# A change to a kernel

A Trainium2 kernel in raw Bass. Each change is traced through the code before it is run; then its result is given, and at the end why.

## The inputs

From the reference program:

~~~python
D_MODEL = 1024
BATCH = 1
SEQ = 256
DEPTH = 1
CHUNK = 64
CONV_A_GROUPS = 8
CONV_A_GROUP_DIM = D_MODEL // 16
CONV_A_DIM = CONV_A_GROUPS * CONV_A_GROUP_DIM
CONV_A_WIDTH = 3
DN_HEADS = 4
DN_HEAD_DIM = D_MODEL // 8
DN_DIM = DN_HEADS * DN_HEAD_DIM
DN_CONV_WIDTH = 4
MIX_DIM = CONV_A_DIM + DN_DIM
IN_PROJ_DIM = 3 * CONV_A_DIM + 4 * DN_DIM + 2 * DN_HEADS
N_GROUPS = 4
EXPERTS_PER_GROUP = 8
N_EXPERTS = N_GROUPS * EXPERTS_PER_GROUP
TOP_K = 2
EXPERT_FF = D_MODEL // 2
MOE_BLOCK = 128
EPS = 1e-6
DEPTH_2 = 2
N_EVEN = (DEPTH_2 + 1) // 2
N_ODD = DEPTH_2 // 2
RET_HEADS = 4
RET_DV = D_MODEL // 2 // RET_HEADS
RET_DK = RET_DV
ROPE_BASE = 10000.0
GLA_HEADS = 4
GLA_DV = D_MODEL // 2 // GLA_HEADS
GLA_DK = GLA_DV // 2
GLA_RANK = 16
GLA_TAU = 16.0
AB_IN = sum(AB_SIZES)
HGRN_DK = 128
HGRN_HEADS = D_MODEL // HGRN_DK
HGRN_DV = D_MODEL // HGRN_HEADS
C_IN = 4 * D_MODEL
D_FF = ((8 * D_MODEL // 3 + 255) // 256) * 256
N_EXPERTS_2 = 8
_drawn_inputs = setup_inputs
def setup_inputs(seed=0):
    out = dict(first_inputs(seed))
    for name, value in second_inputs(seed + 1).items():
        if name != "x":
            out[name + "_2"] = value
    return out
def setup_inputs(seed=0):
    import zlib
    import numpy as np
    out = dict(_drawn_inputs(seed))
    spreads = {}
    factors = {'norm_mix_g_2': 2.91,
     'norm_ffn_g_2': 9.13,
     'final_norm_g_2': 8.076,
     'gla_b_a2_2': 4.074,
     'ret_norm_g_2': 22.853,
     'gla_norm_g_2': 8.0,
     'hgrn_lb_logits_2': 8.0,
     'hgrn_norm_g_2': 30.417}
    for name, (base, spread) in spreads.items():
        noise = np.random.default_rng([zlib.crc32(name.encode()), seed]).standard_normal(out[name].shape)
        drawn = base * np.exp(spread * noise) if base else spread * noise
        out[name] = __import__('jax').numpy.asarray(drawn.astype(out[name].dtype))
    for name, factor in factors.items():
        out[name] = (out[name] * factor).astype(out[name].dtype)
    return out
~~~

## The kernel

This version passes the check below. Parts that the changes do not touch are left out, as marked.

~~~python
from contextlib import ExitStack
import concourse.bass as bass
from concourse import mybir
import numpy as np
F32 = mybir.dt.float32
F32R = mybir.dt.float32r
I32 = mybir.dt.int32
ALU = mybir.AluOpType
ACT = mybir.ActivationFunctionType
AX_X = mybir.AxisListType.X
EXP_LN = "natural_log_exp_and_others"
P = 128
# ... lines 13 to 16 left out
CH = 64
NCH = T // CH
H4 = 4
HC = H4 * T
# ... lines 21 to 102 left out
    def at(self, what):
        return self.sem, self.known[self.label, what] if self.known else 1
    def last(self, back=0):
        return self.sem, self.n - back
def program(nc, known, A):
    found = {}
    ctx = ExitStack()
    with ctx:
# ... lines 111 to 116 left out
        def two_views(name, shape, cuts):
            with ExitStack() as parts:
                rounded = [parts.enter_context(nc.sbuf_tensor(f"{name}_r{n}", [P, size], F32R))
# ... lines 120 to 130 left out
        arena, arena_r = two_views("arena", [P, ARENA], ARENA_CUTS)
# ... lines 132 to 137 left out
        before = consts[:, C_BEFORE:C_BEFORE + P]
# ... lines 139 to 175 left out
        S = {s: steps(f"{s}_scalar") for s in stages}
# ... lines 177 to 199 left out
        TWO = [("bqk", cols(ab_in, 2048)), ("bv", cols(ab_in, 2560)), ("aq", cols(ab_in, 0)),
               ("ak", cols(ab_in, 512)), ("bg", cols(ab_in, 3072)), ("av", cols(ab_in, 1024)),
               ("ag", cols(ab_in, 1536)), ("out2_0", cols(ab_out, 0)), ("out2_1", cols(ab_out, 512))]
# ... lines 203 to 245 left out
        def _(sp):
# ... lines 247 to 324 left out
            for slot in (1, 2, 3, 5, 6, 4, 0):
                sp.wait_ge(*piece_used(last_in("two", slot) if slot < DENSE_SLOTS else "hg1"))
# ... lines 327 to 383 left out
        def normed(dve, st, after=lambda r: None):
# ... lines 385 to 430 left out
        def weights_hi_of(act, st, part, name, quarters, before=None):
# ... lines 432 to 449 left out
        LO_VECTOR = {"mix2": ("bv", "aq", "ak", "bg", "av", "ag"),
                     "hgrn": ("hq0", "hi0", "hg0", "hf1", "hq1", "hi1", "hg1")}
# ... lines 452 to 511 left out
        class ProjectionFill:
            def __init__(self, proj, name):
                self.proj, self.name, self.done = proj, name, 0
            def fill(self, n):
                for _ in range(n):
                    if self.done < 4:
                        self.proj(self.name, (self.done,))
                        self.done += 1
        class OutProjection:
# ... lines 521 to 533 left out
            def fill(self, n):
                for _ in range(n):
                    if self.done == 8:
                        return
                    if self.done == 0:
                        for w in self.waits:
                            self.pe.wait_ge(*w)
                    if self.done % 4 == 0:
                        _, landed_sem, value = piece(self.part, f"{self.tag}_{self.done // 4}")
                        self.pe.wait_ge(landed_sem, value)
                    self.block(self.done, self.early, True)
                    self.done += 1
            def finish(self, ready, following):
                self.fill(8)
# ... lines 548 to 558 left out
        PROJ2 = ["bqk", "bv", "aq", "ak", "bg", "av", "ag", "out2_0", "out2_1"]
# ... lines 560 to 592 left out
        def mixer1_tensor(pe):
# ... lines 594 to 610 left out
            def proj(name, quarters=range(4)):
                project(pe, st, "one", name, free_by(st, PROJ1, name, lambda n, half: [s.at(f"{n}_{half}")]),
                        quarters)
            proj("k")
# ... lines 615 to 626 left out
            for name in ("v", "a_h", "a_c"):
                proj(name)
# ... lines 629 to 637 left out
            proj("a_b", (0, 1))
# ... lines 639 to 646 left out
            proj("a_b", (2, 3))
# ... lines 648 to 660 left out
            proj("z", (0, 1))
# ... lines 662 to 667 left out
            proj("z", (2, 3))
# ... lines 669 to 732 left out
            for c in range(NCH):
                t, off = c // 2, (c % 2) * CH
                if c:
# ... lines 736 to 741 left out
                    out.fill(1)
                    pe.wait_ge(*v.at(f"vn{c}"))
                if c < NCH - 1:
# ... lines 745 to 759 left out
            out.fill(2)
# ... lines 761 to 767 left out
        def mixer1_scalar(act):
# ... lines 769 to 789 left out
            def keep(name, out, func=ACT.Copy, rounded=0):
                b0 = 2 * (PROJ1.index(name) % 2)
                for half in range(2):
                    if half >= rounded:
                        round_next(act, st, "one", PROJ1, name, half)
                    act.wait_ge(*e.at(f"{name}_{half}"))
                    nc.scalar.activation(out(half), bank(b0 + half).rearrange("p (b t) -> p b t", t=T),
                                         func).then_inc(*s.step())
                    s.name(f"{name}_{half}")
# ... lines 799 to 801 left out
            for n, w in enumerate("qkv"):
                keep(w, lambda half: m1_convin[:, 4 * n + 2 * half:4 * n + 2 * half + 2, 3:3 + T])
                if n == 0:
                    gates()
            keep("a_h", lambda half: m1_ahx[:, 2 * half:2 * half + 2, 2:2 + T])
# ... lines 807 to 825 left out
            keep("a_c", lambda half: two(m1_ac, half))
# ... lines 827 to 832 left out
            keep("a_b", lambda half: two(m1_ab, half))
# ... lines 834 to 842 left out
            keep("z", lambda half: two(m1_sz, half), ACT.Silu)
# ... lines 844 to 858 left out
            act.wait_ge(*e.at(f"o{NCH - 1}"))
# ... lines 860 to 884 left out
        def mixer1_vector(dve):
# ... lines 886 to 1038 left out
            for c in range(NCH):
# ... lines 1040 to 1046 left out
                if c < NCH - 1:
# ... lines 1048 to 1089 left out
        class Moe:
            def __init__(self, name, st, part, per, slots, experts, units, groups, gain, router, cell, tables):
# ... lines 1092 to 1098 left out
                self.slot, self.gate = (carve(tables + n * NT * self.width, NT * self.width)
# ... lines 1100 to 1197 left out
        def route_vector(dve, m):
# ... lines 1199 to 1258 left out
            do(nc.vector.memset(m.gate, 0.0))
# ... lines 1260 to 1264 left out
            if g:
                do(nc.vector.tensor_copy(m.by_pass(m.gate), gt.unsqueeze(2).to_broadcast(every)))
# ... lines 1267 to 1286 left out
            else:
# ... lines 1288 to 1306 left out
                for t in range(NT):
# ... lines 1308 to 1311 left out
                    do(nc.vector.tensor_copy(m.by_pass(m.gate)[:, t], inner.unsqueeze(1).to_broadcast([P, m.passes, n])))
# ... lines 1313 to 1453 left out
        def moe_vector(dve, m):
# ... lines 1455 to 1463 left out
            def share(i):
                for t in range(NT):
                    for x in range(per):
                        col = bass.ds(i * per + x, 1)
                        ins = nc.vector.tensor_scalar(pick_block(x_share, t, x, P), consts[:, C_IOTA:C_IOTA + C],
                                                      m.slot[:, t, col], m.gate[:, t, col], ALU.is_equal, ALU.mult)
# ... lines 1470 to 1712 left out
        def moe2_vector(dve):
# ... lines 1714 to 1721 left out
            def share(i):
                C = C2 if isinstance(i, int) and i == LOOP_FROM else slots_of(i - 1)
                dve.wait_ge(sem_["shareT_done"], i + 1)
                for t in range(NT):
                    ins = nc.vector.tensor_scalar(x_share[:, t * P:t * P + C], consts[:, C_IOTA:C_IOTA + C],
                                                  m.slot[:, t, column(i)], m.gate[:, t, column(i)],
# ... lines 1728 to 1785 left out
        class Gated:
            def __init__(self, st, tag, nb, q, k, g, v, gate, y, gain):
                self.st, self.tag, self.nb = st, tag, nb
                self.q, self.k, self.g, self.v, self.gate, self.y, self.gain = q, k, g, v, gate, y, gain
# ... lines 1790 to 1882 left out
            if n == 0:
                chunks = x.g.rearrange("p (b i) -> p b i", i=CH)
                nc.vector.tensor_tensor(x.kl.rearrange("p (b i) -> p b i", i=CH),
                                        chunks[:, :, CH - 1:CH].to_broadcast([P, x.N // CH, CH]), chunks,
                                        ALU.subtract).then_inc(*v.step())
                v.name(tag + "last")
                between()
                return
            size = LEVELS[n - 1]
            w = x.w[n % 2]
            k, q = x.decayed(n)
            dve.wait_ge(*s.at(f"{tag}w{n}"))
            if x.padded or n >= 2:
                dve.wait_ge(*e.at(f"{tag}r{n - 1 if x.padded else n - 2}"))
            if x.padded:
                masked_queries(dve, x, w, q, lambda ap: newer(ap, size))
            else:
                nc.vector.tensor_tensor(newer(q, size), newer(x.q, size), newer(w, size), ALU.mult).then_inc(*v.step())
            nc.vector.tensor_tensor(older(k, size), older(x.k, size), older(w, size), ALU.mult).then_inc(*v.step())
            v.name(f"{tag}z{n}")
            take_scores(dve, x, n - 1)
            between()
            if n == 1:
                dve.wait_ge(*s.at(tag + "el"))
                nc.vector.tensor_tensor(x.kl, x.k, x.kl, ALU.mult).then_inc(*v.step())
                v.name(tag + "kl")
            elif n == 2:
                dve.wait_ge(*s.at(tag + "eg"))
                nc.vector.tensor_copy(c_decay[:, 0:4 * x.nb], x.eg[:, CH - 1::CH]).then_inc(*v.step())
                if x.padded:
                    masked_queries(dve, x, x.eg, x.qd, lambda ap: ap)
                else:
                    dve.wait_ge(*v.last())
                    nc.vector.tensor_tensor(x.qd, x.q, x.eg, ALU.mult).then_inc(*v.step())
                v.name(tag + "qd")
            elif n == NL:
                take_scores(dve, x, NL)
        def take_scores(dve, x, n):
            e, v = E[x.st], V[x.st]
            b0 = bank_of(f"r{n}")
            dve.wait_ge(*e.at(f"{x.tag}r{n}"))
            if n == 0:
                nc.vector.tensor_tensor(blocks(c_AT), blocks(bank(b0, 2)), spread(eye), ALU.mult).then_inc(*v.step())
            else:
                dve.wait_ge(*v.at(f"{x.tag}taken{n - 1}"))
                size = LEVELS[n - 1]
                mask = newer(level_mask(n - 1), size).bitcast(I32).unsqueeze(1)\
                    .to_broadcast([P, 8, P // (2 * size), size])
                at, new = (newer(ap, size).rearrange("p (n b) i -> p n b i", n=8) for ap in (c_AT, bank(b0, 2)))
                nc.vector.copy_predicated(at, mask, new).then_inc(*v.step())
            v.name(f"{x.tag}taken{n}")
        def k_rows(pe, x, k, b0=4):
            e = E[x.st]
            for b in range(x.N // 512):
                for j in range(4):
                    mm = nc.tensor.transpose(bank(b0 + b)[:, j * P:(j + 1) * P],
                                             k[:, b * 512 + j * P:b * 512 + (j + 1) * P], eye)
                mm.then_inc(*e.step())
                e.name(f"{x.tag}kr{b}")
        def by_time(ap, t):
# ... lines 1943 to 1949 stand in the diff
            pe.wait_ge(*v.at(tag + "qd"))
            def value(h, t):
                return x.v[:, t * 512 + h * P:t * 512 + (h + 1) * P]
            def add_to_state(c):
                t = c // 2
                if c >= 2:
                    pe.wait_ge(*v.at(f"{tag}S{c - 2}"))
                for h in range(H4):
                    kd = x.keys(c_kd[c % 2], h)[:, t * P:(t + 1) * P]
                    mm = nc.tensor.matmul(bank(4 + c % 2)[:, h * P:(h + 1) * P], kd, value(h, t),
                                          start=True, stop=True)
                mm.then_inc(*e.step())
                e.name(f"{tag}Sp{c}")
            def sums(t):
                pe.wait_ge(*s.at(f"{tag}osq{t}"))
                mm = nc.tensor.matmul(bank_heads(5 - t), ones[:, :], by_time(c_AT, t), start=True, stop=True)
                mm.then_inc(*e.step())
                e.name(f"{tag}osum{t}")
            if x.g is not None:
                pe.wait_ge(*v.at(f"{tag}taken{NL - 1}"))
            add_to_state(0)
            for c in range(NCH):
# ... lines 1972 to 1979 stand in the diff
                    pe.wait_ge(*v.at(f"{tag}taken{NL}"))
                for h in range(H4):
                    o = bank(6 + t)[:, h * P + off:h * P + off + CH]
                    if c:
                        nc.tensor.matmul(o, c_S[(c - 1) % 2][:, h * P:(h + 1) * P],
                                         x.head(x.qd, h)[:, c * CH:(c + 1) * CH], start=True, stop=False)
                    mm = nc.tensor.matmul(o, value(h, t), inst(c_AT, h, t)[:, off:off + CH],
                                          start=(c == 0), stop=True)
                mm.then_inc(*e.step())
# ... lines 1989 to 1996 stand in the diff
            for c in range(NCH - 1):
                between(c)
                dve.wait_ge(*e.at(f"{tag}Sp{c}"))
                if c:
                    dve.wait_ge(*v.at(f"{tag}S{c - 1}"))
                if c > 1:
                    dve.wait_ge(*e.at(f"{tag}o{c - 1}"))
                for h in range(H4):
                    hs = slice(h * P, (h + 1) * P)
                    if c == 0:
                        nc.vector.tensor_copy(c_S[0][:, hs], bank(4)[:, hs]).then_inc(*v.step())
                    else:
                        nc.vector.scalar_tensor_tensor(c_S[c % 2][:, hs], c_S[(c - 1) % 2][:, hs], decay(h, c),
                                                       bank(4 + c % 2)[:, hs], ALU.mult, ALU.add)\
                            .then_inc(*v.step())
                v.name(f"{tag}S{c}")
            if meanwhile:
                meanwhile()
            for t in range(NT):
                y = by_time(x.y, t)
                dve.wait_ge(*s.at(f"{tag}orstd{t}"))
                nc.vector.scalar_tensor_tensor(y, bank_heads(6 + t), x.gain, by_time(c_AT, t), ALU.mult, ALU.mult)\
                    .then_inc(*v.step())
                dve.wait_ge(*v.last())
                dve.wait_ge(*s.at(tag + "gate"))
                nc.vector.tensor_tensor(y, y, by_time(x.gate, t), ALU.mult).then_inc(*v.step())
            v.name(tag + "y")
        def attend_scalar(act, x):
            e, s, tag = E[x.st], S[x.st], x.tag
            for t in range(NT):
                at = by_time(c_AT, t)
                act.wait_ge(*e.at(f"{tag}o{2 * t + 1}"))
                nc.scalar.activation(at, bank_heads(6 + t), ACT.Square).then_inc(*s.step())
                s.name(f"{tag}osq{t}")
                act.wait_ge(*e.at(f"{tag}osum{t}"))
                nc.scalar.activation(at, bank_heads(5 - t), ACT.Ln, bias=eps_col, scale=1.0 / P).then_inc(*s.step())
                act.wait_ge(*s.last())
                nc.scalar.activation(at, at, ACT.Exp, scale=-0.5).then_inc(*s.step())
                s.name(f"{tag}orstd{t}")
        def keep_banks(act, st, name, names, base, out, func=ACT.Copy, scale=1.0, parts=range(2)):
            e, s = E[st], S[st]
            b0 = 2 * ((base + names.index(name)) % 2)
            for half in parts:
                round_next(act, st, "two", names, name, half)
                act.wait_ge(*e.at(f"{name}_{half}"))
                nc.scalar.activation(out(half), bank(b0 + half), func, scale=scale).then_inc(*s.step())
                s.name(f"{name}_{half}")
        def halves(ap):
            return lambda half: ap[:, half * 512:(half + 1) * 512]
        B2 = len(PROJ1)
        a_q, a_k, a_v, a_gate, b_v, b_gate = (carve(tail_at + HC * n, HC) for n in range(6))
        b_q, b_k, b_g = (carve(tail_at + HC * 6 + 512 * n, 512) for n in range(3))
        a_cos, a_sin = (carve(tail_at + HC * 6 + 1536 + T * n, T) for n in range(2))
        a_ang, a_turn = (carve(tail_at + HC * 8 + T * n, T) for n in (1, 2))
        b_low = carve(tail_at + HC * 9, T)
        GLA = Gated("mix2", "b", 2, b_q, b_k, b_g, b_v, b_gate, y_cat[:, HC:2 * HC], param("gla_g"))
        RET = Gated("mix2", "a", 4, a_q, a_k, None, a_v, a_gate, y_cat[:, 0:HC], param("ret_g"))
        def mixer2_tensor(pe):
            st = "mix2"
            e, s, v = E[st], S[st], V[st]
            pe.wait_ge(*v.at("n_weights"))
            for r in range(4):
                pe.wait_ge(*s.at(f"n_sq{r}"))
                for k in (2 * r, 2 * r + 1):
                    for t in range(NT):
                        at = k * T + t * P
                        mm = nc.tensor.matmul(bank(7)[:, 8 * t:8 * t + 8], SQ[:, at:at + P],
                                              n_weights[:, 8 * k:8 * k + 8], start=(k == 0 and t == 0),
                                              stop=(k == KC - 1), skip_group_check=True)
            mm.then_inc(*e.step())
            e.name("n_sum")
            keep_warm(6, 7)
            for n, (steps_of, name, cols_) in enumerate(((V, "n_both", n_second), (S, "n_first", n_first))):
                pe.wait_ge(*steps_of[st].at(name))
                for t in range(NT):
                    mm = nc.tensor.matmul(bank(5 - n)[:, t * P:(t + 1) * P],
                                          cols_[:, 8 * t:8 * t + 1].to_broadcast([P, P]), eye,
                                          start=True, stop=True)
                mm.then_inc(*e.step())
                e.name(("n_rstd", "n_rstd_first")[n])
            keep_warm(6, 6)
            def low():
                pe.wait_ge(*v.at("h"))
                tail = param("tail2", 128).rearrange("p (k n) -> p k n", n=16)
                for k in range(KC):
                    mm = nc.tensor.matmul(bank(6)[0:16, 0:T], tail[:, k, :], hT[:, k, :], start=(k == 0),
                                          stop=(k == KC - 1))
                mm.then_inc(*e.step())
                e.name("low")
            project_first(pe, st, "two", "bqk", low)
            def proj(name, quarters=range(4), rows_=False):
                (project_rows if rows_ else project)(
                    pe, st, "two", name, free_by(st, PROJ2, name, lambda n, half: [s.at(f"{n}_{half}")]), quarters)
            def rotate(x, name):
                for half in range(2):
                    mm = nc.tensor.matmul(bank(4 + half), consts[:, C_ROT:C_ROT + P], x[:, half * 512:(half + 1) * 512],
                                          start=True, stop=True)
                mm.then_inc(*e.step())
                e.name(name)
            pe.wait_ge(*s.at("low"))
            for b in range(2):
                mm = nc.tensor.matmul(bank(7)[:, b * T:(b + 1) * T], param("gla_w", 256)[0:16, b * P:(b + 1) * P],
                                      b_low[0:16, :], start=True, stop=True)
            mm.then_inc(*e.step())
            e.name("z")
            proj("bv", rows_=True)
            pe.wait_ge(*v.at("x"))
            gated_tensor_round(pe, GLA, 0)
            n = 1
            for name in ("aq", "ak", "bg"):
                for half in range(2):
                    proj(name, (2 * half, 2 * half + 1))
                    gated_tensor_round(pe, GLA, n)
                    n += 1
            pe.wait_ge(*s.at("aq_1"))
            pe.wait_ge(*v.at(f"btaken{NL - 1}"))
            rotate(a_q, "rotq")
            proj("av", (0, 1), True)
            pe.wait_ge(*s.at("ak_1"))
            pe.wait_ge(*v.at("q_rotated"))
# ... lines 2117 to 2132 stand in the diff
            e, s, v = E[st], S[st], V[st]
            act.preload_act_table_set(EXP_LN)
            weights_hi_of(act, st, "two", "bqk", range(4))
            for r in range(4):
                act.wait_ge(*waits[r])
                nc.scalar.activation(SQ[:, r * 512:(r + 1) * 512].rearrange("p (k t) -> p k t", t=T), quarter(xT, r),
                                     ACT.Square).then_inc(*s.step())
                s.name(f"n_sq{r}")
            act.wait_ge(*e.at("n_sum"))
            first, second = n_first[:, 0:16], n_second[:, 0:16]
            sums = bank(7)[:, 0:16].rearrange("p (t n) -> p t n", n=8)
            nc.scalar.activation(first.rearrange("p (t n) -> p t n", n=8)[:, :, 0:4], sums[:, :, 0:4], ACT.Ln,
                                 bias=eps_col, scale=1.0 / D).then_inc(*s.step())
            act.wait_ge(*s.last())
            nc.scalar.activation(second.rearrange("p (t n) -> p t n", n=8)[:, :, 0:4],
                                 first.rearrange("p (t n) -> p t n", n=8)[:, :, 0:4], ACT.Exp, scale=-1.0)\
                .then_inc(*s.step())
            s.name("n_first2")
            nc.scalar.activation(first.rearrange("p (t n) -> p t n", n=8)[:, :, 0:4],
                                 first.rearrange("p (t n) -> p t n", n=8)[:, :, 0:4], ACT.Exp, scale=-0.5)\
                .then_inc(*s.step())
            s.name("n_first")
            act.wait_ge(*v.at("n_second"))
            nc.scalar.activation(second.rearrange("p (t n) -> p t n", n=8)[:, :, 0:4],
                                 second.rearrange("p (t n) -> p t n", n=8)[:, :, 0:4], ACT.Ln, bias=eps_col,
                                 scale=1.0 / D).then_inc(*s.step())
            act.wait_ge(*s.last())
            nc.scalar.activation(second.rearrange("p (t n) -> p t n", n=8)[:, :, 0:4],
                                 second.rearrange("p (t n) -> p t n", n=8)[:, :, 0:4], ACT.Exp, scale=-0.5)\
                .then_inc(*s.step())
            s.name("n_second")
            tokens_hi(act, st)
            act.wait_ge(*v.at("angles"))
            nc.scalar.activation(a_sin, a_ang, ACT.Sin).then_inc(*s.step())
            nc.scalar.activation(a_cos, a_turn, ACT.Sin).then_inc(*s.step())
            s.name("sincos")
            act.preload_act_table_set(EXP_LN)
            def keep(name, out, **kw):
                keep_banks(act, st, name, PROJ2, B2, out, **kw)
            for half, (name, out, scale) in enumerate((("bqk_0", b_q, 64 ** -0.5), ("bqk_1", b_k, 1.0))):
                round_next(act, st, "two", PROJ2, "bqk", half)
                act.wait_ge(*e.at(name))
                nc.scalar.activation(out, bank(2 * (B2 % 2) + half), ACT.Copy, scale=scale).then_inc(*s.step())
                s.name(name)
                if half == 0:
                    act.wait_ge(*e.at("low"))
                    nc.scalar.activation(b_low[0:16, :], bank(6)[0:16, 0:T], ACT.Copy).then_inc(*s.step())
                    s.name("low")
            act.wait_ge(*v.at("z"))
            nc.scalar.activation(c_qt[:, 0:512], c_qt[:, 0:512], ACT.Exp).then_inc(*s.step())
            act.wait_ge(*s.last())
            nc.scalar.activation(c_qt[:, 0:512], c_qt[:, 0:512], ACT.Ln, bias=1.0).then_inc(*s.step())
            s.name("softplus")
            keep("bv", halves(b_v))
            s.name("bv")
            n = 1
            for name, out, kw in (("aq", a_q, {}), ("ak", a_k, {"scale": float(P) ** -0.5}), ("bg", b_gate, {})):
                for part in range(2):
                    gated_scalar_round(act, GLA, n)
                    keep(name, halves(out), parts=(part,), **kw)
                    if n == 3:
                        gated_scalar_rows(act, GLA)
                    n += 1
            act.wait_ge(*s.last())
            nc.scalar.activation(b_gate, b_gate, ACT.Silu).then_inc(*s.step())
            s.name("bgate")
# ... lines 2199 to 2206 stand in the diff
                    for h in (2 * b, 2 * b + 1):
                        nc.scalar.activation(c_kd[half][:, h * T:(h + 1) * T],
                                             bank(4 + b)[:, (h % 2) * T:(h % 2 + 1) * T], ACT.Copy,
                                             scale=c_retk[:, half * 4 + h:half * 4 + h + 1]).then_inc(*s.step())
            s.name("akd")
            nc.scalar.activation(a_gate, a_gate, ACT.Silu).then_inc(*s.step())
            s.name("agate")
            act.preload_act_table_set(EXP_LN)
            attend_scalar(act, RET)
        def mixer2_pool(pool):
            weights_lo_of(nc.gpsimd, G, "mix2", "two", "bqk")
        def mixer2_vector(dve):
            st = "mix2"
            e, s, v = E[st], S[st], V[st]
            def do(ins):
                ins.then_inc(*v.step())
                dve.wait_ge(*v.last())
            first, second, sums = (x[:, 0:16].rearrange("p (t n) -> p t n", n=8) for x in (n_first, n_second, bank(7)))
            dve.wait_ge(*s.at("n_first2"))
            nc.vector.tensor_tensor(second[:, :, 0:4], second[:, :, 0:4], sums[:, :, 4:8], ALU.mult)\
                .then_inc(*v.step())
            v.name("n_second")
            dve.wait_ge(*s.at("n_second"))
            nc.vector.tensor_tensor(second[:, :, 0:4], first[:, :, 0:4], second[:, :, 0:4], ALU.mult)\
                .then_inc(*v.step())
            v.name("n_both")
            dve.wait_ge(*e.at("n_rstd"))
            for r in range(4):
                nc.vector.tensor_tensor(quarter(hT, r), quarter(hT, r), bank(5)[:, 0:T].unsqueeze(1).to_broadcast([P, 2, T]),
                                        ALU.mult).then_inc(*v.step())
                v.name(f"h{r}")
            v.name("h")
            tokens_lo(dve, st)
            dve.wait_ge(loaded_positions, 16)
            do(nc.vector.tensor_copy(a_ang, a_pos))
            do(nc.vector.tensor_scalar(a_ang, a_ang, consts[:, C_FREQ:C_FREQ + 1], None, ALU.mult))
            magic = float(3 << 22)
            do(nc.vector.tensor_scalar(a_turn, a_ang, float(1 / (2 * np.pi)), magic, ALU.mult, ALU.add))
            do(nc.vector.tensor_scalar(a_turn, a_turn, -magic, None, ALU.add))
            for part in (6.28125, 0.0019340515136718750, 2 * np.pi - 6.28125 - 0.0019340515136718750):
                do(nc.vector.scalar_tensor_tensor(a_ang, a_turn, -float(part), a_ang, ALU.mult, ALU.add))
            limit = 3.1415925
            do(nc.vector.tensor_scalar(a_ang, a_ang, limit, -limit, ALU.min, ALU.max))
            do(nc.vector.scalar_tensor_tensor(a_turn, a_ang, -1.0, a_ang, ALU.mult, ALU.min))
            nc.vector.tensor_scalar(a_turn, a_turn, float(np.pi / 2), None, ALU.add).then_inc(*v.step())
            v.name("angles")
            dve.wait_ge(*e.at("n_rstd_first"))
            for k in range(KC):
                nc.vector.scalar_tensor_tensor(xT[:, k, :], xT[:, k, :], param("final_g", 1, k), bank(4)[:, 0:T],
                                               ALU.mult, ALU.mult).then_inc(*v.step())
            v.name("x")
            for half in range(2):
                do(nc.vector.tensor_scalar(c_retk[:, half * 4:half * 4 + 4], consts[:, C_RETK:C_RETK + 4],
                                           consts[:, C_HALF + half:C_HALF + half + 1], None, ALU.mult))
            v.name("retk")
            lo_on_vector(st, "bv", (0, 1))
            dve.wait_ge(*e.at("z"))
            for b in range(2):
                do(nc.vector.tensor_scalar(b_g[:, b * T:(b + 1) * T], bank(7)[:, b * T:(b + 1) * T],
                                           param("gla_b", 1, b), None, ALU.add))
            nc.vector.scalar_tensor_tensor(c_qt[:, 0:512], b_g, -1.0, b_g, ALU.mult, ALU.min).then_inc(*v.step())
            v.name("z")
            lo_on_vector(st, "bv", (2, 3))
            dve.wait_ge(*s.at("softplus"))
            do(nc.vector.scalar_tensor_tensor(b_g, b_g, 0.0, c_qt[:, 0:512], ALU.min, ALU.subtract))
            do(nc.vector.tensor_scalar(b_g, b_g, 1.0 / 16.0, None, ALU.mult))
            cumulate(dve, GLA)
            dve.wait_ge(*v.last())
# ... lines 2275 to 2281 left out
            for n in range(NL + 1):
                gated_vector_round(dve, GLA, n, lambda: lo_on_vector(st, *halves_lo[n]))
# ... lines 2284 to 2297 left out
            attend_vector(dve, GLA, lambda h, c: c_decay[:, (h // 2) * 4 + c:(h // 2) * 4 + c + 1],
                          between=lambda c: lo_on_vector(st, "ag", ag_lo[c]))
# ... lines 2300 to 2307 left out
            for c in range(NCH):
# ... lines 2309 to 2312 left out
            attend_vector(dve, RET, lambda h, c: CHUNK_DECAY[h])
# ... lines 2314 to 2435 left out
            st = "ffn"
            e, s, v = E[st], S[st], V[st]
            normed(dve, st)
            tokens_lo(dve, st)
            def hidden_lo(c):
                dve.wait_ge(*s.at(f"hid_hi{c}"))
                if c >= 2:
                    dve.wait_ge(*e.at(f"ffn_d{c - 2}_1"))
                nc.vector.tensor_tensor(f_hid_lo[c % 2], f_hid[c % 2], f_hid_hi[c % 2].bitcast(F32), ALU.subtract)\
                    .then_inc(*v.step())
                v.name(f"hid_lo{c}")
            def after(what, c):
                if what == "u":
                    dve.wait_ge(*s.at(f"silu{c}"))
                    dve.wait_ge(*e.at(f"ffn_gu{c}_1"))
                    if c >= 2:
                        dve.wait_ge(*v.at(f"hid_lo{c - 2}"))
                    nc.vector.tensor_tensor(f_hid[c % 2], f_silu[c % 2], bank(2 * (c % 2) + 1), ALU.mult)\
                        .then_inc(*v.step())
                    v.name(f"hid{c}")
                if what == "g" and c:
                    hidden_lo(c - 1)
                elif what == "u" and c == FFC - 1:
                    hidden_lo(c)
            ffn_steps(lambda n: ffn_weights_lo(dve, n), after)
            dve.wait_ge(*e.at(f"ffn_d{FFC - 1}_1"))
            for b in range(4):
                x = xT[:, 2 * b:2 * b + 2, :]
                nc.vector.tensor_tensor(x, x, bank(4 + b).rearrange("p (b t) -> p b t", t=T), ALU.add)\
                    .then_inc(*v.step())
                v.name(f"x_d_{b}")
            v.name("x")
            for r in range(4):
                with_gain(dve, "hgrn", param("mix2_g", 8, 8), r, v.at(f"x_d_{r}"))
        B3 = len(PROJ1) + len(PROJ2)
        HG = []
        for half in range(2):
            g_, k_, q_, v_, gate_ = (carve(tail_at + HC * (5 * half + n), HC) for n in range(5))
            HG.append(Gated("hgrn", f"h{half}", 4, q_, k_, g_, v_, gate_, y_cat[:, half * HC:(half + 1) * HC],
                            param("hgrn_g")))
        def hgrn_tensor(pe):
            st = "hgrn"
            e, s, v = E[st], S[st], V[st]
            keep_warm(3, 8)
            pe.wait_ge(*V["ffn"].at("x"))
            for r in range(4):
                norm_tensor(pe, st, r)
            keep_warm(6, 10)
            project_first(pe, st, "two", "hf0")
            def proj(name, quarters=range(4)):
                (project_rows if name[1] == "i" else project)(
                    pe, st, "two", name, free_by(st, PROJ3, name, lambda n, half: [s.at(f"{n}_{half}")]), quarters)
            for what in "qi":
                proj(f"h{what}0")
            pe.wait_ge(*s.at("hq0_1"))
            gated_tensor_round(pe, HG[0], 0)
            n = 1
            for name in ("hg0", "hf1", "hq1"):
                for half in range(2):
                    proj(name, (2 * half, 2 * half + 1))
# ... lines 2496 to 2502 stand in the diff
            for n in range(NL + 1):
# ... lines 2504 to 2509 stand in the diff
            out.finish(v.at("h1y"), lambda r: route_quarter(pe, M2, r))
        def hgrn_scalar(act):
            st = "hgrn"
            e, s, v = E[st], S[st], V[st]
            act.preload_act_table_set(EXP_LN)
            weights_hi_of(act, st, "two", "hf0", range(4))
            norm_scalar(act, st, residual("ffn", "d"))
            tokens_hi(act, st)
            act.wait_ge(*v.at("lbdiff"))
            nc.scalar.activation(c_small[:, 40:56], c_small[:, 40:56], ACT.Exp).then_inc(*s.step())
            s.name("lbexp")
            act.wait_ge(*v.at("bounds"))
            def keep(half, what, out, **kw):
                keep_banks(act, st, f"h{what}{half}", PROJ3, B3, out, **kw)
            def sigmoid(half, part):
                x = HG[half]
                out = x.y[:, part * 512:(part + 1) * 512]
                act.wait_ge(*v.at(f"h{half}u{part}"))
                nc.scalar.activation(out, x.k[:, part * 512:(part + 1) * 512], ACT.Ln, bias=1.0).then_inc(*s.step())
                act.wait_ge(*s.last())
                nc.scalar.activation(out, out, ACT.Exp, scale=-1.0).then_inc(*s.step())
                s.name(f"h{half}sig{part}")
                act.wait_ge(*s.last())
                for h in (2 * part, 2 * part + 1):
                    hs = slice(h * T, (h + 1) * T)
                    n = half * H4 + h
                    nc.scalar.activation(x.g[:, hs], x.y[:, hs], ACT.Ln, bias=c_lb[:, n:n + 1],
                                         scale=c_omlb[:, n:n + 1]).then_inc(*s.step())
                s.name(f"h{half}ln{part}")
            for part in range(2):
                keep(0, "f", halves(HG[0].k), func=ACT.Exp, scale=-1.0, parts=(part,))
                sigmoid(0, part)
            keep(0, "q", halves(HG[0].q), func=ACT.Silu)
            act.preload_act_table_set(EXP_LN)
            keep(0, "i", halves(HG[0].v))
            s.name("h0v")
            n = 1
            for half, what, kw in ((0, "g", {}), (1, "f", {"func": ACT.Exp, "scale": -1.0}), (1, "q", {})):
                for part in range(2):
                    gated_scalar_round(act, HG[0], n)
                    keep(half, what, halves({"g": HG[0].gate, "f": HG[1].k, "q": HG[1].q}[what]), parts=(part,), **kw)
                    if n == 3:
                        gated_scalar_rows(act, HG[0])
                    if n in (4, 5):
                        sigmoid(1, n - 4)
                    n += 1
            act.wait_ge(*s.last())
            nc.scalar.activation(HG[1].q, HG[1].q, ACT.Silu).then_inc(*s.step())
            s.name("hq1_silu")
            nc.scalar.activation(HG[0].gate, HG[0].gate, ACT.Silu).then_inc(*s.step())
            s.name("h0gate")
# ... lines 2561 to 2568 stand in the diff
                    gated_scalar_rows(act, HG[1])
                if n == 2:
                    nc.scalar.activation(HG[1].gate, HG[1].gate, ACT.Silu).then_inc(*s.step())
                    s.name("h1gate")
                    act.preload_act_table_set(EXP_LN)
            attend_scalar(act, HG[1])
        def hgrn_pool(pool):
            weights_lo_of(nc.gpsimd, G, "hgrn", "two", "hf0")
        def hgrn_vector(dve):
            st = "hgrn"
            e, s, v = E[st], S[st], V[st]
            def do(ins):
                ins.then_inc(*v.step())
                dve.wait_ge(*v.last())
            lb = param("lb", 16)
            l0, l1 = c_small[:, 40:48], c_small[:, 48:56]
            m = c_small[:, 56:64]
            dve.wait_ge(*V["ffn"].at("x"))
            do(nc.vector.tensor_tensor(m, lb[:, 0:8], lb[:, 8:16], ALU.max))
            do(nc.vector.tensor_tensor(l0, lb[:, 0:8], m, ALU.subtract))
            do(nc.vector.tensor_tensor(l1, lb[:, 8:16], m, ALU.subtract))
            v.name("lbdiff")
            normed(dve, st)
            tokens_lo(dve, st)
            dve.wait_ge(*s.at("lbexp"))
            do(nc.vector.tensor_tensor(m, l0, l1, ALU.add))
            do(nc.vector.reciprocal(m, m))
            do(nc.vector.tensor_tensor(l0, l0, m, ALU.mult))
            do(nc.vector.tensor_tensor(l1, l1, m, ALU.mult))
            do(nc.vector.tensor_tensor(l1, l1, l0, ALU.add))
            do(nc.vector.tensor_tensor(c_lb, l1, l0, ALU.subtract))
            do(nc.vector.tensor_scalar(c_omlb, c_lb, -1.0, 1.0, ALU.mult, ALU.add))
            do(nc.vector.tensor_scalar(c_lb, c_lb, 1e-19, None, ALU.max))
            do(nc.vector.tensor_scalar(c_kscale, c_omlb, float(P) ** -0.5, None, ALU.mult))
            v.name("bounds")
            def forget_start(half, part):
                x = HG[half]
                at = slice(part * 512, (part + 1) * 512)
                dve.wait_ge(*s.at(f"hf{half}_{part}"))
                nc.vector.tensor_scalar(x.k[:, at], x.k[:, at], BIG, None, ALU.min).then_inc(*v.step())
                v.name(f"h{half}u{part}")
            def forget_end(half, part):
                x = HG[half]
                dve.wait_ge(*s.at(f"h{half}sig{part}"))
                for h in (2 * part, 2 * part + 1):
                    hs = slice(h * T, (h + 1) * T)
                    n = half * H4 + h
                    nc.vector.scalar_tensor_tensor(x.k[:, hs], x.k[:, hs], c_kscale[:, n:n + 1], x.y[:, hs],
                                                   ALU.mult, ALU.mult).then_inc(*v.step())
            def second(half, between=lambda: None):
                x = HG[half]
                dve.wait_ge(*s.at(f"h{half}ln1"))
                cumulate(dve, x)
                between()
                dve.wait_ge(*v.last())
                dve.wait_ge(*s.at("hq0_1" if half == 0 else "hq1_silu"))
                v.name(f"h{half}ready")
            for part in range(2):
                forget_start(0, part)
                lo_on_vector(st, "hq0", (2 * part, 2 * part + 1))
            forget_end(0, 0)
            lo_on_vector(st, "hi0", (0, 1))
            forget_end(0, 1)
            second(0, lambda: lo_on_vector(st, "hi0", (2, 3)))
            halves_lo = [(name, quarters) for name in ("hg0", "hf1", "hq1", "hi1") for quarters in ((0, 1), (2, 3))]
            for n in range(NL + 1):
                gated_vector_round(dve, HG[0], n, lambda: lo_on_vector(st, *halves_lo[n]))
# ... lines 2636 to 2643 left out
            attend_vector(dve, HG[0], decay, lambda: second(1), lambda c: lo_on_vector(st, "hg1", hg1_lo[c]))
            for n in range(NL + 1):
                gated_vector_round(dve, HG[1], n)
            attend_vector(dve, HG[1], decay)
# ... lines 2648 to 2696 left out
def laid_out(inputs):
# ... lines 2698 to 2707 left out
    parts = {
# ... lines 2709 to 2720 left out
    out["small"] = np.ascontiguousarray(np.concatenate([parts[n] for n, _ in _SMALL], axis=1))
# ... lines 2722 to 2734 left out
    core = {"target_bir_lowering": False, "num_devices": 1, "dynamic_dma_scratch_size": 1024}
# ... lines 2736 to 2741 left out
~~~

## The check

Each version is built for the chip and then run in the instruction-level simulator with its race detector on. The run must end, and the outputs must be finite and agree with the reference within bounds. A version can fail by a data race, a semaphore race, a deadlock, NaN or inf, wrong values, a read of memory that it has not written, or a refusal by the build. The simulator fills memory that was never written with NaN and refuses most reads of bytes that still belong to an earlier tile. The race detector takes semaphore waits and drains, with what follows from them, as order. Queue order serves between TensorE's matmuls and transposes, except in the row-tile case below; on another engine it does not order a compute instruction's write after an earlier compute instruction's read, whatever the distance. It also counts as data races, when nothing orders them, two engines on one PSUM bank and 32-partition quadrant, reads included; two matmuls from different row tiles of one tiling mode into one bank and quadrant; and two Pool instructions in which different Q7 cores both read or both write the same 16 partitions, the cores being counted from each operand's start partition. A wait on an engine's compute instruction covers its earlier compute instructions. Most reads of SBUF or PSUM bytes last written under another tensor's name are refused, padding included.

## Change 1, to the kernel above

~~~diff
--- before.py
+++ after.py
@@ -1943,7 +1943,7 @@
             return per_head(ap)[:, :, t * P:(t + 1) * P]
         def bank_heads(b):
             return bank(b).rearrange("p (h i) -> p h i", h=H4)
-        def attend_tensor(pe, x, out=None):
+        def attend_tensor(pe, x, out, fills=(1, 1, 2, 1, 2)):
             e, s, v, tag = E[x.st], S[x.st], V[x.st], x.tag
             pe.wait_ge(*s.at(tag + "kd"))
             pe.wait_ge(*s.at(tag + "v"))
@@ -1972,8 +1972,7 @@
                 t, off = c // 2, (c % 2) * CH
                 if c < NCH - 2:
                     add_to_state(c + 1)
-                if out:
-                    out.fill(2 if c == 2 else 1)
+                out.fill(fills[c])
                 if c:
                     pe.wait_ge(*v.at(f"{tag}S{c - 1}"))
                 elif x.g is not None:
@@ -1989,8 +1988,7 @@
                 e.name(f"{tag}o{c}")
                 if c == 2:
                     sums(0)
-            if out:
-                out.fill(2)
+            out.fill(fills[NCH])
             sums(1)
         def attend_vector(dve, x, decay, meanwhile=None, between=lambda c: None):
             e, s, v, tag = E[x.st], S[x.st], V[x.st], x.tag
@@ -2117,16 +2115,18 @@
             rotate(a_k, "rotk")
             proj("av", (2, 3), True)
             pe.wait_ge(*v.at("k_rotated"))
-            attend_tensor(pe, GLA, ProjectionFill(proj, "ag"))
+            ag = ProjectionFill(proj, "ag")
+            attend_tensor(pe, GLA, ag, (1, 1, 1, 0, 0))
+            ag.fill(1)
             pe.wait_ge(*v.at("rotated"))
             pe.wait_ge(*v.at("by"))
             scores(pe, RET, "r0", a_k, a_q, 6)
             out = OutProjection(pe, st, "two", "out2", y_cat, range(4, 8), [s.at("ag_0"), s.at("ag_1"), s.at("av_1")])
-            out.fill(2)
             pe.wait_ge(*s.at("borstd1"))
             k_rows(pe, RET, a_k)
+            out.fill(2)
             pe.wait_ge(*v.at("ataken"))
-            attend_tensor(pe, RET, out)
+            attend_tensor(pe, RET, out, (1, 1, 1, 0, 1))
             out.finish(v.at("ay"), lambda r: norm_tensor(pe, "ffn", r))
         def mixer2_scalar(act, waits):
             st = "mix2"
@@ -2199,8 +2199,9 @@
             act.preload_act_table_set(EXP_LN)
             keep("av", halves(a_v))
             s.name("av")
-            keep("ag", halves(a_gate))
+            keep("ag", halves(a_gate), parts=(0,))
             attend_scalar(act, GLA)
+            keep("ag", halves(a_gate), parts=(1,))
             for b in range(2):
                 act.wait_ge(*e.at(f"akr{b}"))
                 for half in range(2):
@@ -2496,7 +2497,8 @@
                     gated_tensor_round(pe, HG[0], n)
                     n += 1
             proj("hi1")
-            attend_tensor(pe, HG[0], ProjectionFill(proj, "hg1"))
+            hg1 = ProjectionFill(proj, "hg1")
+            attend_tensor(pe, HG[0], hg1, (1, 1, 1, 0, 0))
             out = OutProjection(pe, st, "two", "out3", y_cat, range(4), [v.at("h0y"), s.at("hg1_1")])
             pe.wait_ge(*s.at("h0orstd1"))
             pe.wait_ge(*s.at("hq1_silu"))
@@ -2504,6 +2506,8 @@
                 if n == 1:
                     pe.wait_ge(*v.at("h0y"))
                 gated_tensor_round(pe, HG[1], n)
+                if n == 0:
+                    hg1.fill(1)
                 if n >= 2:
                     out.fill(1)
             attend_tensor(pe, HG[1], out)
@@ -2561,8 +2565,9 @@
             act.preload_act_table_set(EXP_LN)
             keep(1, "i", halves(HG[1].v))
             s.name("h1v")
-            keep(1, "g", halves(HG[1].gate))
+            keep(1, "g", halves(HG[1].gate), parts=(0,))
             attend_scalar(act, HG[0])
+            keep(1, "g", halves(HG[1].gate), parts=(1,))
             for n in range(1, NL + 1):
                 gated_scalar_round(act, HG[1], n)
                 if n == 3:
~~~

### Trace

1. The hunks, in order.
- `attend_tensor` takes a mandatory `out` and a tuple `fills`, indexed by c = 0..3 and by `NCH` = 4.
- Both `if out:` guards go.
- mixer2 tensor: `ag` quarters follow (1, 1, 1, 0, 0), with the last one issued after `attend_tensor`. `out.fill(2)` moves behind `k_rows` (banks 4 and 5). RET fills become (1, 1, 1, 0, 1).
- mixer2 scalar: the second half of `ag`, which writes `a_gate[:, 512:1024]`, moves behind `attend_scalar(act, GLA)`.
- hgrn tensor: `hg1` quarter 3 moves behind round 0 of `HG[1]`.
- hgrn scalar: `hg1` part 1 moves behind `attend_scalar(act, HG[0])`.

2. Default fills. T = 256 and CH = 64 give four chunks, so the tuple (1, 1, 2, 1, 2) has indices 0..4. The old code filled 1, 1, 2, 1 and then 2, which is identical. The printed calls are GLA, RET, HG[0] and HG[1], and all pass `out`. The signature and indices hold.

3. `ag` quarters. Trips c = 0, 1, 2 issue quarters 0, 1, 2. Trip 3 and index 4 issue nothing, and `ag.fill(1)` issues quarter 3. `done` ends at 4, so every quarter is produced exactly once. For RET, the fills are 2 + 1 + 1 + 1 + 0 + 1 = 6, and `self.fill(8)` in `finish` brings `done` to 8. No block is lost.

4. Can `ag` deadlock? ACT first keeps half 0, whose quarters 0 and 1 PE issues in trips 0 and 1. It then runs `attend_scalar`: `bo1`, `bosum0`, `bo3`, `bosum1`. PE reaches `sums(1)` with no fill after quarter 2's in trip 2, so none of these needs half 1 to be kept. PE then issues quarter 3, and ACT, past `borstd1`, keeps it. Vector's low parts for `ag` are issued by `between=lambda c: lo_on_vector(st, "ag", ag_lo[c])` over c = 0..2, before GLA's final loop. Quarter 3 does not depend on `by`. PE's next waits are `rotated` and `by`, which come after the fill. No cycle appears in the printed lines. The bodies of `round_next` and `free_by` are left out.

5. PSUM around the moved `out.fill(2)`. The projection pieces use banks 0 to 3, and `OutProjection` waits on `s.at("ag_0")`, `s.at("ag_1")` and `s.at("av_1")` before its first block. The later keep of `ag_1` is thus still ahead of any overwrite of its bank. `k_rows` writes banks 4 and 5 after `pe.wait_ge(*s.at("borstd1"))`, which covers ACT's reads of `bank_heads(5 - t)`. The block's own bank lines are left out, but its start condition still covers every keep involved.

6. What did the old position of `out.fill(2)` give to others? Formerly PE waited for `ag_1` and then issued `k_rows`, whose last transposes increment `akr0` and `akr1`. ACT's `act.wait_ge(*e.at(f"akr{b}"))` therefore implied that `ag_1` had completed. In the new order `k_rows` comes first and `out.fill(2)` second. The `akr` values now imply only `borstd1` and earlier ACT work, and `ag_1` is issued after `borstd1`. That implication is lost.

7. Who reads `a_gate` next? On ACT the new sequence is:
- `attend_scalar(act, GLA)`
- `keep("ag", halves(a_gate), parts=(1,))`, which writes columns 512..1023 from its bank and steps to `ag_1`
- waits on `akr0` and `akr1`, each followed by four copies into `c_kd`
- `nc.scalar.activation(a_gate, a_gate, ACT.Silu)` with no wait of its own

The question is whether some wait covers the half-1 write. Previously `attend_scalar` stood between keep and Silu, and its `act.wait_ge(*s.last())` before the Exp covered both keeps. That wait now precedes the part-1 keep. The eight `akd` activations step S but ACT never waits on S. `akr` does not cover the write, by step 6. `s.name("akd")` is only a label.

8. Can anything else order them? The table preload stands after the Silu. The Silu may need a table load of its own, but a table load is a timing cost on the ScalarE page. The page mentions a DRAIN beside it, while the kernel writes `act.wait_ge(*s.last())` before the comparable `b_gate` Silu, so it does not rely on that. Eight intervening copies make stale data unlikely in practice, and the simulated value may well be right. The check, however, counts waits and drains as order and grants no queue order to compute instructions on ACT. The Silu both reads and rewrites bytes of an unawaited ACT write: an unordered read after write and write after write over `a_gate[:, 512:1024]`. Half 0 remains covered by `attend_scalar`.

9. A counterweight: after `s.name("n_first2")` the passing code overwrites `first` right behind an ACT read of it, with no wait between. That is a write after a read, in the same footprint. It shows the detector may tolerate some same-engine pairs, but it is not a read after an unawaited write. For those the printed ACT code waits, as between Ln and Exp in `attend_scalar`. The doubt lowers certainty without closing the finding.

10. hgrn. Trips issue quarters 0, 1, 2 of `hg1`. Quarter 3 follows `gated_tensor_round(pe, HG[1], 0)`. ACT meanwhile sits at the `hg1_1` keep. Vector's round 0 for `n == 0` needs no new ACT result in its printed branch, and `HG[1].q` came from `hq1_silu`, earlier. PE waits for `h0y` only at n = 1, after the fill. `out.fill(1)` starts at n = 2 and waits for `hg1_1`. No cycle is visible. The `HG[1].gate` Silu stands at n = 2 behind two `gated_scalar_round` calls whose bodies are left out, so its cover for part 1 cannot be read here.

11. Weighing. Fill counts, banks and progress hold. The `a_gate` pair is met on every schedule, since neither ACT's own waits nor the route through PE contains `ag_1`. The forecast is a data race report on SBUF at the `a_gate` Silu. The remaining chance of a pass lies in a table load acting as a drain or the detector accepting distance on ACT.

Verdict before the run: it fails with a data race (chance of passing: 22 in 100).

### Result

The version failed with a data race.

~~~text
RaceCondition: Single-core race (core 0)
READ(arena) without proper synchronization with prior op WRITE(arena) which is Activation instruction #272, but this READ is only synchronized with Activation instructions through #271.
Prior Instruction I-13128 : ACT Activation wait:S[mix2_tensor]>=52 out=[dt.float32@arena_set+13824:[[20700, 128], [1, 512]]] in=[dt.float32@psum_set+1536:[[4096, 128], [1, 512]], 0, 1, 0] func=ActivationFunctionType.Copy  update:S[mix2_scalar]++1
Current Instruction I-13139 : ACT Activation out=[dt.float32@arena_set+13312:[[20700, 128], [1, 1024]]] in=[dt.float32@arena_set+13312:[[20700, 128], [1, 1024]], 0, 1, 0] func=ActivationFunctionType.Silu  update:S[mix2_scalar]++1
~~~

## Trying a fix

Steps 7 and 8 found this. WRITE #272 is the ag_1 keep, psum_set+1536 (bank 3) into arena_set+13824, 512 columns; the READ, the Silu from arena_set+13312 over 1024 columns, is ordered through #271 only. Step 10's HG[1].gate Silu likely has the same gap.

~~~diff
--- before.py
+++ after.py
@@ -2211,4 +2211,5 @@
                                              scale=c_retk[:, half * 4 + h:half * 4 + h + 1]).then_inc(*s.step())
             s.name("akd")
+            act.wait_ge(*s.last())
             nc.scalar.activation(a_gate, a_gate, ACT.Silu).then_inc(*s.step())
             s.name("agate")
@@ -2574,4 +2575,5 @@
                     gated_scalar_rows(act, HG[1])
                 if n == 2:
+                    act.wait_ge(*s.last())
                     nc.scalar.activation(HG[1].gate, HG[1].gate, ACT.Silu).then_inc(*s.step())
                     s.name("h1gate")
~~~

Each wait covers every earlier ACT step of its stage, so both halves of the gate are written before its Silu. The waits name only ACT increments already issued ahead of them, so they add no cycle and change no count. The risk is a second fault hidden behind the first, above all in hgrn, where hg1's quarter 3 and its keep moved past code that is left out. Chance of passing: 84 in 100.

The patched version passed the check.

The run confirms that the first wait cures the reported fault; the patched version was not run on a chip. `s.last()` also waits for the eight `akd` copies, which the Silu does not need, so it orders somewhat more than the fault asks for. The change is kept whole. The hgrn wait rests on left-out lines, as the cause's "likely" says; no run tested that hunk alone, so its need is not proven.

## Why change 1 failed

The deciding rule is the check's: waits and drains, with what follows from them, count as order, and among compute instructions queue order serves only between TensorE's matmuls and transposes, except in the row-tile case. Before the change, `attend_scalar`'s own `act.wait_ge(*s.last())` stood between both keeps and the Silu. The Trainium skill's VectorE page reports stale same-engine reads, a ScalarE case included, without a semaphore. One intervening DVE operation removes them in the Vector cases. The ScalarE case there is of an operation and the next one, while here eight activations stand between, so harm on a chip is unsettled.

The trace in hindsight. The forecast before the first run was right, and by the right cause. Steps 6 and 7 decided it.

Step 10 is false in "PE waits for `h0y` only at n = 1": `out` also lists `v.at("h0y")` in its waits, taken at its first fill, n = 2. That wait is already met by then, so the progress argument stands.

The failing result settles the doubt of steps 8 and 9 for this pair: neither the eight copies nor any table load that may stand before the Silu counted as order. Steps 4, 5 and 10 rested partly on left-out bodies; the pass of the patched version bears out the finding of steps 4 and 10 that nothing deadlocks. The `HG[1].gate` doubt stays open, since the patched version adds a wait there and no run went without it once the first fault was gone.

To carry over. When a write on ScalarE, or on another engine that queue order does not serve, is moved past a block whose `wait_ge` on the engine's own last step used to cover it, trace a wait or a drain, direct or through another engine, from that write to the next read or write of its bytes, and check whether a reordered TensorE wait also stopped carrying it.
